# How the mLSTM score stage computes its last diagonal block, and the query storage that went with it

A Trainium2 kernel in Tile, reviewed for correctness before it was run.

## The reference

~~~python
import jax, jax.numpy as jnp
from jax import lax
import numpy as np
D_MODEL = 1024
BATCH = 1
SEQ = 512
DEPTH = 1
DEC_BATCH = 1
DEC_SEQ = 32
PAST_LEN = 128
CHUNK = 64
PLE_DIM = 256
M_HEADS = 4
M_INNER = 2 * D_MODEL
M_HD = M_INNER // M_HEADS
CONV_W = 4
H_EXPAND = 128
H_WIDTH = D_MODEL
H_HEADS = H_WIDTH // H_EXPAND
IN_SIZES = (M_INNER, M_INNER, M_INNER, M_HEADS, M_HEADS, H_WIDTH, H_WIDTH, H_WIDTH, H_WIDTH, D_MODEL, D_MODEL)
N_IN = 3 * M_INNER + 2 * M_HEADS + 4 * H_WIDTH + 2 * D_MODEL
EPS = 1e-6
kernel_name = 'mlstm_hgrn2_gated_stream_step'
def _rmsnorm(x, g):
    xf = x.astype(jnp.float32)
    y = xf * lax.rsqrt(jnp.mean(xf * xf, axis=-1, keepdims=True) + EPS)
    return (y * g.astype(jnp.float32)).astype(x.dtype)
def _head_layernorm(h, g):
    mu = jnp.mean(h, axis=-1, keepdims=True)
    d = h - mu
    y = d * lax.rsqrt(jnp.mean(d * d, axis=-1, keepdims=True) + EPS)
    return y.reshape(h.shape[0], h.shape[1], -1) * g
def _head_rmsnorm(h, g):
    y = h * lax.rsqrt(jnp.mean(h * h, axis=-1, keepdims=True) + EPS)
    return y.reshape(h.shape[0], h.shape[1], -1) * g
def _causal_conv(u, buf, w, b):
    T = u.shape[1]
    xp = jnp.concatenate([buf, u], axis=1)
    y = b + xp[:, 0:T] * w[0]
    for j in range(1, CONV_W):
        y = y + xp[:, j:j + T] * w[j]
    return y, xp[:, -(CONV_W - 1):]
def _to_chunks(a, L):
    a = a.reshape(a.shape[:2] + (a.shape[2] // L, L) + a.shape[3:])
    return jnp.moveaxis(a, 2, 0)
def _from_chunks(a):
    a = jnp.moveaxis(a, 0, 2)
    return a.reshape(a.shape[:2] + (a.shape[2] * a.shape[3],) + a.shape[4:])
def _mlstm_chunk(carry, inp):
    C, n, m = carry
    q, k, v, ig, lf = inp
    L = q.shape[2]
    causal = jnp.tril(jnp.ones((L, L), dtype=bool))
    b = jnp.cumsum(lf, axis=-1)
    logd = jnp.where(causal, b[..., :, None] - b[..., None, :] + ig[..., None, :], -jnp.inf)
    m_prev = b + m[..., None]
    m_t = jnp.maximum(m_prev, jnp.max(logd, axis=-1))
    dmat = jnp.exp(logd - m_t[..., None])
    w_inter = jnp.exp(m_prev - m_t)
    s = jnp.einsum('bhtd,bhsd->bhts', q, k) * dmat
    num = w_inter[..., None] * jnp.einsum('bhed,bhtd->bhte', C, q) + jnp.einsum('bhts,bhse->bhte', s, v)
    den = w_inter * jnp.einsum('bhd,bhtd->bht', n, q) + jnp.sum(s, axis=-1)
    h = num / jnp.maximum(jnp.abs(den), jnp.exp(-m_t))[..., None]
    m_last = m_t[..., -1]
    w_last = jnp.exp(b[..., -1:] - b + ig - m_last[..., None])
    decay = jnp.exp(m_prev[..., -1] - m_last)
    C_new = decay[..., None, None] * C + jnp.einsum('bhs,bhse,bhsd->bhed', w_last, v, k)
    n_new = decay[..., None] * n + jnp.einsum('bhs,bhsd->bhd', w_last, k)
    return (C_new, n_new, m_last), h
def _hgrn_chunk(S, inp):
    q, k, v, lf = inp
    L = q.shape[2]
    causal = jnp.tril(jnp.ones((L, L), dtype=bool))[:, :, None]
    g = jnp.cumsum(lf, axis=2)
    dec = jnp.exp(jnp.where(causal, g[:, :, :, None, :] - g[:, :, None, :, :], -jnp.inf))
    a = jnp.einsum('bhtc,bhtsc,bhsc->bhts', q, dec, k)
    o = jnp.einsum('bhtc,bhce->bhte', q * jnp.exp(g), S) + jnp.einsum('bhts,bhse->bhte', a, v)
    g_last = g[:, :, -1:, :]
    S_new = jnp.exp(g_last[:, :, 0, :])[..., None] * S + jnp.einsum('bhsc,bhse->bhce', k * jnp.exp(g_last - g), v)
    return S_new, o
def _mlstm(q, k, v, ig, lf, C, n, m):
    L = min(CHUNK, q.shape[2])
    xs = (_to_chunks(q, L), _to_chunks(k, L), _to_chunks(v, L), _to_chunks(ig, L), _to_chunks(lf, L))
    (C, n, m), h = lax.scan(_mlstm_chunk, (C, n, m), xs)
    return _from_chunks(h), C, n, m
def _hgrn(q, k, v, lf, S):
    L = min(CHUNK, q.shape[2])
    xs = (_to_chunks(q, L), _to_chunks(k, L), _to_chunks(v, L), _to_chunks(lf, L))
    S, o = lax.scan(_hgrn_chunk, S, xs)
    return _from_chunks(o), S
def _split_points():
    pts, acc = [], 0
    for s in IN_SIZES[:-1]:
        acc += s
        pts.append(acc)
    return pts
def _trunk(x, p, conv0, C0, n0, m0, S0, norm_g, w_in, b_ig, b_fg, conv_w, conv_b, w_qm, w_km,
           mnorm_g, m_skip, w_brm, hgrn_lb, hnorm_g, w_brh, w_out, w_ple, w_pg, final_g):
    f32 = jnp.float32
    B_, T, _ = x.shape
    lb_all = jnp.cumsum(jax.nn.softmax(hgrn_lb.astype(f32), axis=0), axis=0)
    h = x
    convs, Cs, ns, ms, Ss = [], [], [], [], []
    for l in range(DEPTH):
        xn = _rmsnorm(h, norm_g[l])
        proj = xn @ w_in[l]
        u, v_m, z_m, ig_pre, fg_pre, q_h, f_h, i_h, g_h, ga, gb = jnp.split(proj, _split_points(), axis=-1)
        c, conv_new = _causal_conv(u, conv0[l].astype(u.dtype), conv_w[l], conv_b[l])
        c = jax.nn.silu(c).astype(f32)
        ch = c.reshape(B_, T, M_HEADS, M_HD)
        qm = jnp.einsum('bthd,hde->bhte', ch, w_qm[l].astype(f32))
        km = jnp.einsum('bthd,hde->bhte', ch, w_km[l].astype(f32)) * (M_HD ** -0.5)
        vm = v_m.astype(f32).reshape(B_, T, M_HEADS, M_HD).transpose(0, 2, 1, 3)
        ig = (ig_pre.astype(f32) + b_ig[l].astype(f32)).transpose(0, 2, 1)
        lf = jax.nn.log_sigmoid(fg_pre.astype(f32) + b_fg[l].astype(f32)).transpose(0, 2, 1)
        hm, C_new, n_new, m_new = _mlstm(qm, km, vm, ig, lf, C0[l].astype(f32), n0[l].astype(f32), m0[l].astype(f32))
        hm = _head_layernorm(hm.transpose(0, 2, 1, 3), mnorm_g[l].astype(f32))
        hm = (hm + m_skip[l].astype(f32) * c) * jax.nn.silu(z_m.astype(f32))
        ya = hm.astype(x.dtype) @ w_brm[l]
        lb = lb_all[l]
        f_lin = f_h.astype(f32)
        lfh = jnp.log(lb + (1.0 - lb) * jax.nn.sigmoid(f_lin))
        kh = (1.0 - lb) * jax.nn.sigmoid(-f_lin)
        qh = jax.nn.silu(q_h.astype(f32))
        to_heads = lambda a: a.reshape(B_, T, H_HEADS, H_EXPAND).transpose(0, 2, 1, 3)
        oh, S_new = _hgrn(to_heads(qh), to_heads(kh), to_heads(i_h.astype(f32)), to_heads(lfh), S0[l].astype(f32))
        oh = _head_rmsnorm(oh.transpose(0, 2, 1, 3), hnorm_g[l].astype(f32)) * jax.nn.silu(g_h.astype(f32))
        yb = oh.astype(x.dtype) @ w_brh[l]
        y = jax.nn.sigmoid(ga) * ya + jax.nn.sigmoid(gb) * yb
        h = h + y @ w_out[l]
        h = h + jax.nn.sigmoid(h @ w_pg[l]) * (p[l] @ w_ple[l])
        convs.append(conv_new); Cs.append(C_new); ns.append(n_new); ms.append(m_new); Ss.append(S_new)
    out = _rmsnorm(h, final_g)
    return out, jnp.stack(convs), jnp.stack(Cs), jnp.stack(ns), jnp.stack(ms), jnp.stack(Ss)
def setup_inputs(seed: int = 0) -> dict:
    key = jax.random.key(seed)
    ks = jax.random.split(key, 32)
    nrm = lambda k, s, sc: jax.random.normal(k, s, jnp.float32) * sc
    return {
        'x_prompt': nrm(ks[0], (BATCH, SEQ, D_MODEL), 1.0),
        'x_sample': nrm(ks[1], (DEC_BATCH, DEC_SEQ, D_MODEL), 1.0),
        'state_conv': nrm(ks[2], (DEPTH, DEC_BATCH, CONV_W - 1, M_INNER), 1.0),
        'state_mlstm_C': nrm(ks[3], (DEPTH, DEC_BATCH, M_HEADS, M_HD, M_HD), 0.05),
        'state_mlstm_n': nrm(ks[4], (DEPTH, DEC_BATCH, M_HEADS, M_HD), 0.05),
        'state_mlstm_m': nrm(ks[5], (DEPTH, DEC_BATCH, M_HEADS), 1.0),
        'state_hgrn': nrm(ks[6], (DEPTH, DEC_BATCH, H_HEADS, H_EXPAND, H_EXPAND), 0.1),
        'p_prompt': nrm(ks[7], (DEPTH, BATCH, SEQ, PLE_DIM), 1.0),
        'p_sample': nrm(ks[8], (DEPTH, DEC_BATCH, DEC_SEQ, PLE_DIM), 1.0),
        'norm_g': 1.0 + nrm(ks[9], (DEPTH, D_MODEL), 0.1),
        'w_in': nrm(ks[10], (DEPTH, D_MODEL, N_IN), D_MODEL ** -0.5),
        'b_ig': nrm(ks[11], (DEPTH, M_HEADS), 0.1),
        'b_fg': jnp.linspace(3.0, 6.0, M_HEADS)[None, :] + nrm(ks[12], (DEPTH, M_HEADS), 0.1),
        'conv_w': nrm(ks[13], (DEPTH, CONV_W, M_INNER), CONV_W ** -0.5),
        'conv_b': nrm(ks[14], (DEPTH, M_INNER), 0.02),
        'w_qm': nrm(ks[15], (DEPTH, M_HEADS, M_HD, M_HD), M_HD ** -0.5),
        'w_km': nrm(ks[16], (DEPTH, M_HEADS, M_HD, M_HD), M_HD ** -0.5),
        'mnorm_g': 1.0 + nrm(ks[17], (DEPTH, M_INNER), 0.1),
        'm_skip': 1.0 + nrm(ks[18], (DEPTH, M_INNER), 0.1),
        'w_brm': nrm(ks[19], (DEPTH, M_INNER, D_MODEL), M_INNER ** -0.5),
        'hgrn_lb': nrm(ks[20], (DEPTH + 1, H_WIDTH), 0.1),
        'hnorm_g': 1.0 + nrm(ks[21], (DEPTH, H_WIDTH), 0.1),
        'w_brh': nrm(ks[22], (DEPTH, H_WIDTH, D_MODEL), H_WIDTH ** -0.5),
        'w_out': nrm(ks[23], (DEPTH, D_MODEL, D_MODEL), D_MODEL ** -0.5),
        'w_ple': nrm(ks[24], (DEPTH, PLE_DIM, D_MODEL), PLE_DIM ** -0.5),
        'w_pg': nrm(ks[25], (DEPTH, D_MODEL, D_MODEL), D_MODEL ** -0.5),
        'final_g': 1.0 + nrm(ks[26], (D_MODEL,), 0.1),
    }
def reference(x_prompt, x_sample, state_conv, state_mlstm_C, state_mlstm_n, state_mlstm_m, state_hgrn,
              p_prompt, p_sample, norm_g, w_in, b_ig, b_fg, conv_w, conv_b, w_qm, w_km, mnorm_g, m_skip,
              w_brm, hgrn_lb, hnorm_g, w_brh, w_out, w_ple, w_pg, final_g):
    f32 = jnp.float32
    B_ = x_prompt.shape[0]
    conv0 = jnp.zeros((DEPTH, B_, CONV_W - 1, M_INNER), x_prompt.dtype)
    C0 = jnp.zeros((DEPTH, B_, M_HEADS, M_HD, M_HD), f32)
    n0 = jnp.zeros((DEPTH, B_, M_HEADS, M_HD), f32)
    m0 = jnp.zeros((DEPTH, B_, M_HEADS), f32)
    S0 = jnp.zeros((DEPTH, B_, H_HEADS, H_EXPAND, H_EXPAND), f32)
    y_prompt, conv_p, C_p, n_p, m_p, S_p = _trunk(
        x_prompt, p_prompt, conv0, C0, n0, m0, S0, norm_g, w_in, b_ig, b_fg, conv_w, conv_b, w_qm, w_km,
        mnorm_g, m_skip, w_brm, hgrn_lb, hnorm_g, w_brh, w_out, w_ple, w_pg, final_g)
    y_sample, conv_s, C_s, n_s, m_s, S_s = _trunk(
        x_sample, p_sample, state_conv, state_mlstm_C, state_mlstm_n, state_mlstm_m, state_hgrn,
        norm_g, w_in, b_ig, b_fg, conv_w, conv_b, w_qm, w_km,
        mnorm_g, m_skip, w_brm, hgrn_lb, hnorm_g, w_brh, w_out, w_ple, w_pg, final_g)
    return (y_prompt, y_sample, conv_p, C_p, n_p, m_p, S_p, conv_s, C_s, n_s, m_s, S_s)
_drawn_inputs = setup_inputs
def setup_inputs(seed=0):
    import zlib
    import numpy as np
    out = dict(_drawn_inputs(seed))
    spreads = {}
    factors = {'state_hgrn': 8.0, 'm_skip': 3.442}
    for name, (base, spread) in spreads.items():
        noise = np.random.default_rng([zlib.crc32(name.encode()), seed]).standard_normal(out[name].shape)
        drawn = base * np.exp(spread * noise) if base else spread * noise
        out[name] = __import__('jax').numpy.asarray(drawn.astype(out[name].dtype))
    for name, factor in factors.items():
        out[name] = (out[name] * factor).astype(out[name].dtype)
    return out
~~~

## The kernel before

This version deadlocked:

~~~text
DeadlockException: Deadlock detected!
Tile emc_8198 (needed by I-8201, InstMemset from kernel.py::900) is waiting for a slot of tag 'emc' (without tag= or offset=, a tile's tag is its name) of pool 'tp' (bufs=2); all of that tag's slots are held by emc_4066, emc_6193.
Tile den_8197 (needed by I-8200, InstMemset from kernel.py::899) is waiting for a slot of tag 'den' (without tag= or offset=, a tile's tag is its name) of pool 'tp' (bufs=2); all of that tag's slots are held by den_4065, den_6192.
Tile stat_8196 (needed by I-8199, InstMemset from kernel.py::898) is waiting for a slot of tag 'stat' (without tag= or offset=, a tile's tag is its name) of pool 'tp' (bufs=2); all of that tag's slots are held by stat_4064, stat_6191.
Tile at0_9218 (needed by I-9219, InstMemset from kernel.py::1316) is waiting for a slot of tag 'bc' of pool 'tp' (bufs=2); all of that tag's slots are held by bc2_5055, bc3_7182.
Tile ws322_3570 (needed by I-3571, InstTensorTensor from kernel.py::372) is waiting for a slot of tag 'wu' of pool 'wp' (bufs=5); all of that tag's slots are held by ws120_3301, ws122_3487, ws220_3303, ws222_3489, ws320_3419.
[cut]
~~~

Parts that the change does not touch are left out, as marked.

~~~python
from contextlib import ExitStack, nullcontext
import numpy as np
import concourse.bass as bass
import concourse.tile as tile
from concourse import mybir
from concourse._compat import with_exitstack
F32 = mybir.dt.float32
F32R = mybir.dt.float32r
I32 = mybir.dt.int32
U8 = mybir.dt.uint8
AF = mybir.ActivationFunctionType
ALU = mybir.AluOpType
AX = mybir.AxisListType
P = 128
D = 1024
KD = D // P
NS = 32
NP = 512
T = NS + NP
TH = T // 2
MH = 4
HD = 512
KH = HD // P
HH = 8
NB = NP // P
VW = HD + 4
VH = VW // 2
EPS = 1e-6
NEG = -1e30
HB = NP // 2 + NS
LEVELS = (1, 2, 4, 8, 16, 32, 64)
GAP = 20
QUADS = P // NS
STEPS = (2, 3, 3, 3, 3, 3, 3)
SLOT = 550
NSLOT = 22
NEVAC = 12
WP = 512
NRAW = 8
NSUM = 5
LEAD = 3
NPIECE = 5
AHEAD = 3
GW = 64
GN = 36
SCRATCH = 1024
RAWAHEAD = 4
WQ = 256
BRCONV = 2
EARLY = 8
WARM = 8
U3AT = 1
LASTBR = 2
WSPLIT = 256
U5, U7, U4, U6 = range(4)
TAIL = (5, 4)
V_FG, V_CW, V_CB, V_MG, V_SK, V_LB, V_HG, V_CS, V_GV = 0, 8, 72, 88, 104, 120, 136, 144, 192
NV = 195
@with_exitstack
def hybrid_step(ctx: ExitStack, tc: tile.TileContext, a, o):
    nc = tc.nc
    V, S, G, PE = nc.vector, nc.scalar, nc.gpsimd, nc.tensor
    cp = ctx.enter_context(tc.tile_pool(name="cp", bufs=1))
    wp = ctx.enter_context(tc.tile_pool(name="wp", bufs=NPIECE))
    xp = ctx.enter_context(tc.tile_pool(name="xp", bufs=KD // 2))
    sp = ctx.enter_context(tc.tile_pool(name="sp", bufs=NSLOT))
    tp = ctx.enter_context(tc.tile_pool(name="tp", bufs=2))
    pa = ctx.enter_context(tc.tile_pool(name="pa", bufs=2, space=bass.MemoryType.PSUM))
    dr = ctx.enter_context(tc.tile_pool(name="dr", bufs=1, space=bass.MemoryType.DRAM))
    pd = ctx.enter_context(tc.tile_pool(name="pd", bufs=4, space=bass.MemoryType.PSUM))
    def slot(name, dt=F32):
        return sp.tile([P, SLOT], dt, tag="s", name=name)
    def eslot(name, dt=F32):
        return sp.tile([P, SLOT], dt, tag="e", name=name, bufs=NEVAC)
    def small(name, shape, dt=F32, bufs=2, tag=None):
        return tp.tile(shape, dt, tag=tag or name, name=name, bufs=bufs)
    def two(ap):
        return ap.rearrange("p (a b) -> p a b", a=2)
    def phalves(name):
        return [pd.tile([P, 512], F32, tag="h", name=f"{name}{b}") for b in range(2)]
    def half(b):
        return slice(b * TH, (b + 1) * TH)
    def paux(name):
        return pa.tile([P, 2, 512], F32, tag="a", name=name)
    def split(src, name):
        hi, lo = slot(name + "h", F32R), slot(name + "l", F32R)
        S.copy(hi[:, :T], src)
        V.tensor_tensor(lo[:, :T], src, hi[:, :T].bitcast(F32), ALU.subtract)
        return hi, lo
    def pair_tile(name, ring):
        t = xp.tile([P, 2 * T], F32R, tag=f"x{ring}", name=name)
# ... lines 92 to 97 left out
    def raw_piece(src, name):
        raw = wp.tile([P, WP], F32, tag="wr", name=name, bufs=NRAW)
# ... lines 100 to 102 left out
    def split_piece(raw, name, cols=WP, chunk=WP, eng=V):
        hi = wp.tile([P, WP], F32R, tag="wh", name=name + "h")
        lo = wp.tile([P, WP], F32R, tag="wl", name=name + "l")
# ... lines 106 to 114 left out
    def gate_weight(src, name):
# ... lines 116 to 118 left out
        for i, tag in enumerate(("wh", "wl")):
            t = wp.tile([P, WP], F32R, tag=tag, name=f"{name}{i}")
# ... lines 121 to 151 left out
    vec = cp.tile([P, NV], F32, name="vec")
# ... lines 153 to 157 left out
    NF = 3
# ... lines 159 to 169 left out
    ident = cp.tile([P, P], F32, name="ident")
    pick(ident, ALU.not_equal, 0, 1, -1, 0.0, 1.0)
    ones = cp.tile([P, 2], F32, name="ones")
    G.memset(ones, 1.0)
    zero4 = cp.tile([P, 4], F32, name="zero4")
    G.memset(zero4, 0.0)
    one4 = cp.tile([P, 4], F32, name="one4")
# ... lines 177 to 236 left out
    uo = cp.tile([P, 16, 2, 3], F32, name="uo")
    ya_d = dr.tile([KD, P, T], F32, name="ya_d")
    ya = []
    st8 = [dict(ub=[], cc=[], cs=[], vt=[], z=[]) for _ in range(MH)]
    cmask = cp.tile([P, P], F32, name="cmask")
    pick(cmask, ALU.is_ge, 0, -1, 1, 0.0, NEG)
    anti = cp.tile([P, P], F32, name="anti")
    pick(anti, ALU.not_equal, 1 - P, 1, 1, 0.0, 1.0)
    cmask3 = cp.tile([3 * NS, NS], F32, name="cmask3")
    vone = cp.tile([3 * NS, 4], F32, name="vone")
# ... lines 247 to 249 left out
    def masks():
        t = cp.tile([P, T], F32, tag="lm", name="lmask")
# ... lines 252 to 254 left out
    def xf_sums(k):
        ring = f"x{int(k in (1, 2))}"
        h = xp.tile([P, 4, TH], F32R, tag=ring, name=f"xfh{k}")
        l = xp.tile([P, 4, TH], F32R, tag=ring, name=f"xfl{k}")
        u = cp.tile([P, T], F32, tag="lm", name=f"xu{k}")
        x11, x12 = u[:, one], u[:, other]
        x21, x22 = (tp.tile([P, TH], F32, tag="half", name=f"xv{k}{b}", bufs=3) for b in range(2))
# ... lines 262 to 323 left out
    class Two:
# ... lines 325 to 334 left out
        def sum_tile(self, name):
            self.sums[name] = wp.tile([P, WP], F32, tag="wu", name=f"w{name}{self.unit}", bufs=NSUM)
# ... lines 337 to 413 left out
        def keep(self, name, ps):
            t = tp.tile([P, TH], F32, tag="half", name=f"{name}{self.unit}", bufs=3)
# ... lines 416 to 453 left out
    ALONE, HEAD, NEXT, PAIR = (0, 1, 2, 3), (0, 3, 1, 6, 5, 9, 11), (0, 3, 5, 6, 8, 9, 11), (0, 1, 5, 4, 6, 9, 10)
# ... lines 455 to 516 left out
    def conv_first(ft, ub):
        G.tensor_copy(uo[:, ft, 0, :], ub[:, 547:550])
        G.tensor_copy(uo[:, ft, 1, :], ub[:, 32:35])
        cv = slot(f"cv{ft}")
        S.activation(cv[:, :547], ub[:, :547], AF.Identity, scale=vcol(V_CW + 4 * ft), bias=vcol(V_CB + ft))
        return cv
# ... lines 523 to 527 left out
    def conv_silu(ft, cv):
        c = slot(f"c{ft}")
        S.activation(c[:, :NS], cv[:, :NS], AF.Silu)
        S.activation(c[:, NS:T], cv[:, 35:547], AF.Silu)
        return c
    def conv(h):
        t = st8[h]
        ft = h * KH + len(t["cc"])
        ub = t["ub"][len(t["cc"])]
        cv = conv_first(ft, ub)
        conv_rest(ft, ub, cv)
        c = conv_silu(ft, cv)
        t["cc"].append(c)
        t["cs"].append(split(c[:, :T], f"cs{ft}"))
    def fill(h):
        def value(f, t):
            st8[h]["vt"][f] = t
        def gate(f, t):
            act = S.activation(t[:, :T], t[:, :T], AF.Silu)
            st8[h]["z"][f] = (t, act)
        def gate_one(f, acc):
            z = eslot(f"z{h}{f}")
            for b in range(2):
                with tc.high_priority():
                    out = V.tensor_copy(z[:, b * TH : (b + 1) * TH], acc[b][:, :TH])
            st8[h].setdefault("copies", []).append(out)
            act = S.activation(z[:, :T], z[:, :T], AF.Silu)
            st8[h]["z"][f] = (z, act)
        def inner_tile(f):
            ub = conv_tile((h + 1) * KH + f)
            return ub, conv_parts(ub)
        def inner(f, ub):
            st8[h + 1]["ub"][f] = ub
            if f == 0:
                conv(h + 1)
        st8[h]["z"] = [None] * KH
        todo = []
        if h:
            st8[h]["vt"] = [None] * KH
            todo += [pair("v", f, 16 + h * KH + f, lambda f: plain(eslot(f"vt{h}{f}")), value) for f in (0, 2)]
            todo += [pair("z", f, 32 + h * KH + f, lambda f: plain(eslot(f"z{h}{f}")), gate) for f in (0, 2)]
        else:
            todo += [One(("z", f), 32 + f, TH, lambda acc, f=f: gate_one(f, acc)) for f in range(KH)]
        if h + 1 < MH:
            st8[h + 1]["ub"] = [None] * KH
            todo += [pair("u", f, (h + 1) * KH + f, inner_tile, inner) for f in (0, 2)]
        return todo
    def stage_gates(fg, ig):
        e, bl, *rr, m, em = (slot(f"row{i}")[:MH, :T] for i in range(KD))
        lf = wl = e
        nm = m
        ct = tp.tile([P, T + NS], F32, tag="bc", name="rst")
        rst = ct[:MH, :T]
        ct = tp.tile([P, T + NS], F32, tag="bc", name="d0")
        d0 = ct[:MH, :T]
        S.activation(fg, fg, AF.Identity, bias=gv[:, 1:2])
        yield
        V.scalar_tensor_tensor(e, fg, -1.0, fg, ALU.mult, ALU.min)
        S.activation(e, e, AF.Exp)
        S.activation(e, e, AF.Ln, bias=1.0)
        yield
        V.scalar_tensor_tensor(lf, fg, 0.0, e, ALU.min, ALU.subtract)
        G.memset(rst, 1.0)
        G.memset(rst[:, 0:1], 0.0)
        G.memset(rst[:, NS:T:P], 0.0)
        V.tensor_tensor_scan(bl, rst, lf, 0.0, ALU.mult, ALU.add)
        V.scalar_tensor_tensor(rr[0], ig, gv[:, 0:1], bl, ALU.add, ALU.subtract)
        G.memset(d0, 0.0)
        ble = lambda b: bl[:, NS + b * P + P - 1 : NS + b * P + P]
        for b in range(1, NB):
            V.tensor_copy(d0[:, NS + b * P : NS + b * P + 1], ble(b - 1))
        V.tensor_tensor_scan(m[:, :NS], d0[:, :NS], rr[0][:, :NS], gv[:, 2:3], ALU.add, ALU.max)
        V.tensor_tensor_scan(m[:, NS:], d0[:, NS:], rr[0][:, NS:], 0.0, ALU.add, ALU.max)
        V.tensor_tensor(em, bl, m, ALU.add)
        mo = small("mo", [MH, 2])
        V.tensor_copy(mo[:, 0:1], em[:, T - 1 : T])
        V.tensor_copy(mo[:, 1:2], em[:, NS - 1 : NS])
        for i in range(1, NB):
            for b in range(NB - i):
                c = slice(NS + b * P, NS + (b + 1) * P)
                V.tensor_scalar(rr[i][:, c], rr[i - 1][:, c], ble(b + i - 1), None, ALU.add)
        wir = small("wir", [MH, NS], bufs=1)
        V.tensor_scalar(nm, m, -1.0, None, ALU.mult)
        yield
        S.activation(em, em, AF.Exp, scale=-1.0)
        S.activation(wir, nm[:, :NS], AF.Exp, bias=gv[:, 2:3])
        for b in range(NB):
            c = slice(NS + b * P, NS + (b + 1) * P)
            S.activation(wl[:, c], rr[NB - 1 - b][:, c], AF.Exp, bias=nm[:, T - 1 : T])
        S.activation(wl[:, :NS], rr[0][:, :NS], AF.Exp, bias=nm[:, NS - 1 : NS])
        nm_d = dr.tile([MH, T + NS], F32, name="nm_d")
        nc.scalar.dma_start(nm_d[:, :T], nm)
        nc.scalar.dma_start(nm_d[:, T:], wir)
        nc.scalar.dma_start(o["m"], mo)
        r3s = []
        r3t = small("r3", [MH, 3, 3 * NS], bufs=1, tag="kws")
        for i, r in enumerate((rr[0], wl, em)):
            r3 = r3t[:, i]
            G.tensor_copy(
                r3.rearrange("p (o t) -> p o t", o=3), r[:, :NS].rearrange("p (o t) -> p o t", o=1).to_broadcast([MH, 3, NS])
            )
            r3s.append(r3)
        yield nm_d, rr, wl, em, r3s
    def stage_cols(rr, wl, em, r3s):
        pc = paux("cols")
        srcs = [(rr[i], b) for i in range(NB) for b in range(NB - i)] + [(wl, b) for b in range(NB)] + [(em, b) for b in range(NB)]
        for i, (r, b) in enumerate(srcs):
            PE.transpose(pc[:, 0, 4 * i : 4 * i + 4], r[:, NS + b * P : NS + (b + 1) * P], ident[:MH, :MH])
        for i, r in enumerate(r3s):
            PE.transpose(pc[: 3 * NS, 1, 4 * i : 4 * i + 4], r, ident[:MH, :MH])
        col = cp.tile([P, 18, MH], F32, name="col")
        V.tensor_copy(col.rearrange("p a b -> p (a b)"), pc[:, 0, :72])
        cols = cp.tile([3 * NS, 3, MH], F32, name="cols")
        V.tensor_copy(cols.rearrange("p a b -> p (a b)"), pc[: 3 * NS, 1, :12])
        combo = {}
        for i in range(NB):
            for b in range(NB - i):
                combo[(b, b + i)] = len(combo)
        return col, cols, combo
    def stage_decay(h):
        bc = tp.tile([P, T + NS], F32, tag="bc", name=f"bc{h}")
        nc.sync.dma_start(bc, nm_d[h : h + 1, :].to_broadcast([P, T + NS]))
        d01 = [slot(f"dm{h}0"), slot(f"dm{h}1")]
        d2 = slot(f"dm{h}2")
        dj = [d01[0][:, 0:512], d01[1][:, 0:384], d2[:, 0:256], d2[:, 256:384]]
        ds = d2[: 3 * NS, 384 : 384 + NS]
        for j in range(NB):
            V.tensor_tensor(dj[j][:, :P], bc[:, NS + j * P : NS + (j + 1) * P], cmask, ALU.add)
        V.tensor_tensor(ds, bc[: 3 * NS, :NS], cmask3, ALU.add)
        for j in range(NB):
            for i in range(j, NB):
                d = dj[j][:, (i - j) * P : (i - j + 1) * P]
                src = d if i == j else bc[:, NS + i * P : NS + (i + 1) * P]
                S.activation(d, src, AF.Exp, bias=col[:, combo[(j, i)], h : h + 1])
        decayed = S.activation(ds, ds, AF.Exp, bias=cols[:, 0, h : h + 1])
        wi = cp.tile([P, NS], F32, name=f"wi{h}")
        G.tensor_copy(wi, bc[:, T : T + NS])
        st8[h].update(dj=dj, ds=ds, wi=wi, decayed=decayed)
    def triple(src, name, after=None):
        t = small(name, [P, KH, 3, NS], bufs=1)
        for f in range(KH):
            with tc.issue_after(after.ins) if after is not None else nullcontext():
                last = G.tensor_copy(t[:, f], src[f][:, :NS].rearrange("p (o t) -> p o t", o=1).to_broadcast([P, 3, NS]))
        return t.rearrange("p f o t -> p f (o t)"), last
    def stage_k(h):
        cs = st8[h]["cs"]
        kf, ks = [], []
        for u in range(2):
            w = st8[h].pop("wk", None) or weight(a["w_km"][h, u], f"wk{h}{u}", eng=V if h else G)
            for f in range(2):
                acc = dense(w, f * P, 256, P, cs, f"k{h}{u}{f}")
                t = eslot(f"kf{h}{u}{f}")
                for b in range(2):
                    read = S.mul(t[:, half(b)], acc[b], HD**-0.5)
                if u == 0:
                    first = read
                kf.append(t)
                kh, kl = slot(f"kh{h}{u}{f}", F32R), slot(f"kl{h}{u}{f}", F32R)
                S.copy(kh[:, :NP], t[:, NS:T])
                V.tensor_tensor(kl[:, :NP], t[:, NS:T], kh[:, :NP].bitcast(F32), ALU.subtract)
                ks.append((kh, kl))
        ksm, copied = triple(kf, "ksm")
        st8[h].update(kf=kf, ks=ks, ksm=ksm, copied=copied)
        return first
    def stage_q(h, u):
        t = st8[h]
        if u == 0:
            t.update(qs=[], qr=slot(f"qr{h}"), qf=small("qf", [P, KH * NS]), qw=small("qw", [P, KH, 2, NS], F32R))
        with tc.high_priority() if u and not h else nullcontext():
            w = t.pop("wq", None) or weight(a["w_qm"][h, u], f"wq{h}{u}")
        for f in range(2):
            acc = dense(w, f * P, 256, P, t["cs"], f"q{h}{u}{f}")
            i = u * 2 + f
            qh, ql = [eslot(f"q{n}{h}{i}", F32R) for n in "hl"] if h else pair_tile(f"q{i}", 1)
            S.copy(t["qf"][:, i * NS : (i + 1) * NS], acc[0][:, :NS])
            S.copy(t["qr"][:, i * P : (i + 1) * P], acc[1][:, TH - P :])
            for b in range(2):
                with tc.high_priority():
                    read = S.copy(qh[:, half(b)], acc[b])
                    low = V.tensor_tensor(ql[:, half(b)], acc[b], qh[:, half(b)].bitcast(F32), ALU.subtract)
            t["qs"].append((qh, ql))
        if u:
            with tc.issue_after(read.ins):
                S.activation(small("silu", [1, 2]), ident[:1, :2], AF.Silu)
        return low
    def stage_scores(h):
        dj, ds, wi, ks, ksm, qs, qf, qw = (st8[h][k] for k in ("dj", "ds", "wi", "ks", "ksm", "qs", "qf", "qw"))
        kf, qr = st8[h]["kf"], st8[h]["qr"]
        for i in range(KH):
            qt = small("qt", [P, NS])
            G.tensor_tensor(qt, qf[:, i * NS : (i + 1) * NS], wi, ALU.mult)
            G.tensor_copy(qw[:, i, 0], qt)
            G.tensor_tensor(qw[:, i, 1], qt, qw[:, i, 0].bitcast(F32), ALU.subtract)
        sh2, sl2 = slot(f"sh2{h}", F32R), slot(f"sl2{h}", F32R)
        st = []
        for j in range(NB):
            pn = paux(f"sc{h}{j}")
            n = NP - j * P
            for f in range(KH):
                if j == NB - 1:
                    PE.matmul(
                        pn[:, 0, :n], kf[f][:, T - P : T], qr[:, f * P : (f + 1) * P], start=(f == 0), stop=(f == KH - 1)
                    )
                    continue
                for i, (x, y) in enumerate(((0, 0), (0, 1), (1, 0))):
                    PE.matmul(
                        pn[:, 0, :n],
                        ks[f][x][:, j * P : (j + 1) * P],
                        qs[f][y][:, NS + j * P : T],
                        start=(f == 0 and i == 0),
                        stop=(f == KH - 1 and i == 2),
                    )
            with tc.high_priority():
                V.tensor_tensor(dj[j], pn[:, 0, :n], dj[j], ALU.mult)
            if j < 2:
                sh, sl = slot(f"sh{h}{j}", F32R)[:, :n], slot(f"sl{h}{j}", F32R)[:, :n]
            else:
                sh, sl = (x[:, (j - 2) * 256 : (j - 2) * 256 + n] for x in (sh2, sl2))
            with tc.high_priority():
                S.copy(sh, dj[j])
                low = V.tensor_tensor(sl, dj[j], sh.bitcast(F32), ALU.subtract)
            st.append((sh, sl))
        pn = paux(f"scs{h}")
        for f in range(KH):
            PE.matmul(
                pn[: 3 * NS, 0, :NS],
                ksm[:, f],
                qf[:, f * NS : (f + 1) * NS],
                start=(f == 0),
                stop=(f == KH - 1),
            )
        dss = small("dss", [3 * NS, NS], F32R)
        V.tensor_tensor(ds, pn[: 3 * NS, 0, :NS], ds, ALU.mult)
        V.tensor_copy(dss, ds)
        V.tensor_tensor(dss[2 * NS :], ds[2 * NS :], dss[2 * NS :].bitcast(F32), ALU.subtract)
        st8[h].update(st=st, dss=dss)
        return low
    def memory(h, f, kw, vv, pool=paux):
        pn = pool(f"C{h}{f}")
        pn = pn if isinstance(pn, list) else [pn[:, 0], pn[:, 1]]
        for b in range(NB):
            for j, (x, y) in enumerate(((0, 0), (0, 1), (1, 0))):
                for g in range(2):
                    PE.matmul(
                        pn[g][:, :VH],
                        kw[b][x][:, f * P : (f + 1) * P],
                        vv[b][y][:, g * VH : (g + 1) * VH],
                        start=(b == 0 and j == 0),
                        stop=(b == NB - 1 and j == 2),
                    )
            if b < NB - 1:
                yield
        co = eslot(f"Co{h}{f}")
        with tc.high_priority():
            for g in range(2):
                S.copy(co[:, g * VH : (g + 1) * VH], pn[g][:, :VH])
        nc.sync.dma_start(o["Cp"][h, f], co[:, :VW])
        yield
    def memory_halves(h, f, kw, vv, pn):
        co = eslot(f"Co{h}{f}")
        for g in range(2):
            c = slice(g * VH, (g + 1) * VH)
            for b in range(NB):
                for j, (x, y) in enumerate(((0, 0), (0, 1), (1, 0))):
                    PE.matmul(
                        pn[g][:, :VH],
                        kw[b][x][:, f * P : (f + 1) * P],
                        vv[b][y][:, c],
                        start=(b == 0 and j == 0),
                        stop=(b == NB - 1 and j == 2),
                    )
            S.copy(co[:, c], pn[g][:, :VH])
            (nc.sync, nc.scalar)[g].dma_start(o["Cp"][h, f][:, c], co[:, c])
    kv_d = dr.tile([2 * NB, 2, P, VW], F32, name="kv_d")
    def mchain(h, pump):
        t = st8[h]
        kf, ksm, wi = t["kf"], t["ksm"], t["wi"]
        kw = []
        for b in range(NB):
            yield 4 if h else 1
            pt = paux(f"kt{h}{b}")
            for f in range(KH):
                PE.transpose(pt[:, 0, f * P : (f + 1) * P], kf[f][:, NS + b * P : NS + (b + 1) * P], ident)
            kh, kl = slot(f"kwh{h}{b}", F32R), slot(f"kwl{h}{b}", F32R)
            wc = col[:, 10 + b, h : h + 1]
            with tc.high_priority():
                S.mul(kh[:, :HD], pt[:, 0, :], wc)
                V.scalar_tensor_tensor(kl[:, :HD], pt[:, 0, :], wc, kh[:, :HD].bitcast(F32), ALU.mult, ALU.subtract)
            kw.append((kh, kl))
        yield 4 if h else 1
        pt = paux(f"kts{h}")
        for f in range(KH):
            PE.transpose(pt[: 3 * NS, 0, f * P : (f + 1) * P], ksm[:, f], ident)
        kws = small("kws", [3 * NS, HD], F32R, bufs=1)
        wc = cols[:, 1, h : h + 1]
        with tc.high_priority():
            S.mul(kws, pt[: 3 * NS, 0, :], wc)
            lo = slice(2 * NS, 3 * NS)
            V.scalar_tensor_tensor(kws[lo], pt[lo, 0, :], wc[lo], kws[lo].bitcast(F32), ALU.mult, ALU.subtract)
        c0 = [eslot(f"c0{h}{f}") for f in range(KH)]
        for f in range(KH):
            nc.sync.dma_start(c0[f][:, :VW], a["C0"][h, f])
        def old(f):
            new = eslot if f < 2 else slot
            ch, cl = new(f"c0h{h}{f}", F32R), new(f"c0l{h}{f}", F32R)
            with tc.high_priority():
                S.copy(ch[:, :VW], c0[f][:, :VW])
                V.tensor_tensor(cl[:, :VW], c0[f][:, :VW], ch[:, :VW].bitcast(F32), ALU.subtract)
            return ch, cl
        if h:
            yield max(0, max(pump.when["v", f] for f in range(KH)) - pump.done)
        vt = t["vt"]
        vv = []
        for b in range(NB):
            yield 1
            pt = paux(f"vt{h}{b}")
            for f in range(KH):
                PE.transpose(pt[:, 0, f * P : (f + 1) * P], vt[f][:, NS + b * P : NS + (b + 1) * P], ident)
            if b < 2:
                vhl = sp.tile([P, 2, SLOT], F32R, tag="d", name=f"vhl{h}{b}", bufs=2)
                vh, vl = vhl[:, 0], vhl[:, 1]
            else:
                vh, vl = slot(f"vh{h}{b}", F32R), slot(f"vl{h}{b}", F32R)
            with tc.high_priority():
                S.copy(vh[:, :HD], pt[:, 0, :])
                V.tensor_tensor(vl[:, :HD], pt[:, 0, :], vh[:, :HD].bitcast(F32), ALU.subtract)
            G.tensor_copy(vh[:, HD:VW], one4)
            G.tensor_copy(vl[:, HD:VW], zero4)
            vv.append((vh, vl))
        yield 1
        pt = paux(f"vts{h}")
        vsm, copied = triple(vt, "vsm", t["copied"])
        for f in range(KH):
            PE.transpose(pt[: 3 * NS, 0, f * P : (f + 1) * P], vsm[:, f], ident)
        vs = small("vs", [3 * NS, VW], F32R, bufs=1)
        with tc.high_priority():
            S.copy(vs[:, :HD], pt[: 3 * NS, 0, :])
        G.tensor_copy(vs[:, HD:VW], vone)
        lo = slice(NS, 2 * NS)
        with tc.high_priority():
            low = V.tensor_tensor(vs[lo, :HD], pt[lo, 0, :], vs[lo, :HD].bitcast(F32), ALU.subtract)
        if h == 0:
            with tc.issue_after(low.ins):
                for k in (1, 2):
                    xf[k] = xf_sums(k)
        yield 4
        olds = [old(0), old(1)]
        def new_memory(f, g):
            pn = pd.tile([P, 512], F32, tag="h", name=f"Cs{h}{f}{g}")
            v = slice(g * VH, (g + 1) * VH)
            PE.matmul(pn[:, :VH], kws[:, f * P : (f + 1) * P], vs[:, v], start=True, stop=True)
            with tc.high_priority():
                V.scalar_tensor_tensor(c0[f][:, v], c0[f][:, v], wi[:, NS - 1 : NS], pn[:, :VH], ALU.mult, ALU.add)
            if g:
                nc.sync.dma_start(o["Cs"][h, f], c0[f][:, :VW])
        parts = [(f, g) for f in range(KH) for g in range(2)]
        if h == MH - 1:
            for b in range(NB):
                for i in range(2):
                    nc.sync.dma_start(kv_d[b, i, :, :HD], kw[b][i][:, :HD].bitcast(F32))
                    nc.sync.dma_start(kv_d[NB + b, i, :, :VW], vv[b][i][:, :VW].bitcast(F32))
        else:
            for f in range(KH):
                for _ in memory(h, f, kw, vv):
                    pass
                new_memory(*parts.pop(0))
        st, dss, qw = (t[k] for k in ("st", "dss", "qw"))
        stt = small("stat", [P, NB + 1, 2])
        den = small("den", [P, NB + 1])
# ... lines 897 to 909 left out
        def sample():
            pn = paux(f"nm{h}{NB}")
            for f in (0, 1, 3, 2):
                ch, cl = olds[f]
                last = f == 2
                for g in range(2):
# ... lines 916 to 919 left out
                    for m, x in (low, both) if last else (both, low):
                        PE.matmul(
                            pn[: m * NS, g, :VH],
                            qw.rearrange("p f o t -> p (f o t)")[:, 2 * f * NS : (2 * f + m) * NS],
                            (ch, cl)[x][:, v],
                            start=(f == 0 and x == 0),
                            stop=(last and x == 0),
                        )
            ysm = slot(f"y{h}{NB}")
            with tc.high_priority():
                S.copy(two(ysm[:, :VW]), pn[:, :, :VH])
                yl = slot(f"yl{h}")
                S.copy(two(yl[:NS, :VW]), pn[NS : 2 * NS, :, :VH])
                V.tensor_tensor(ysm[:NS, :VW], ysm[:NS, :VW], yl[:NS, :VW], ALU.add)
                numbers(NB, NS, ysm)
            return ysm
        for i in range(NB):
# ... lines 937 to 939 left out
            for j in range(i + 1):
# ... lines 941 to 949 left out
                if parts and i and (h == MH - 1 or i > 1):
                    new_memory(*parts.pop(0))
            y = slot(f"y{h}{i}")
            with tc.high_priority():
                S.copy(two(y[:, :VW]), pn[:, :, :VH])
# ... lines 955 to 994 left out
    def stage_br(h):
        hs = st8[h]["hs"]
        for u in range(4):
            w = weight(a["w_brm"][h, u], f"wbm{h}{u}")
            for f in range(2):
# ... lines 1000 to 1008 left out
                nc.sync.dma_start(ya_d[u * 2 + f], y)
            if h + 1 < MH and len(st8[h + 1]["cc"]) < KH:
                conv(h + 1)
        st8[h].clear()
        return made[f"wbm{h}31"][1]
    lb, lc = cp.tile([P, HH], F32, name="lb"), cp.tile([P, HH], F32, name="lc")
# ... lines 1015 to 1043 left out
    with tc.manual_schedule(engines={mybir.EngineType.Activation, mybir.EngineType.DVE, mybir.EngineType.PE}):
# ... lines 1045 to 1056 left out
        for k in range(KD):
# ... lines 1058 to 1064 left out
            if k == 1:
                load(KD - 2)
                load(KD - 1)
            sqk = slot(f"r0q{k}")[:, :T]
            if k not in (0, 2):
                S.activation(sqk, t[:, :T], AF.Square)
# ... lines 1071 to 1094 left out
        steps(acc[3], w3, range(U3AT, KD))
        rb = slot("rb")
        S.copy(rb[:, NS:T], pb[:, 0, :])
        S.copy(rb[:, :NS], pb[:, 1, :NS])
        conv_scale(uin[0])
        def norm(k):
            t = xt[k]
            V.scalar_tensor_tensor(t[:, :T], t[:, :T], t[:, T : T + 1], rb[:, :T], ALU.mult, ALU.mult)
            xh = cp.tile([P, T], F32R, name=f"xh{k}")
            xl = cp.tile([P, T], F32R, name=f"xl{k}")
# ... lines 1105 to 1113 left out
        for k in range(KD):
            both = ((GW + GN, x0[k][0]), (GN, x0[k][1]))
            for m, xx in both if k < KD - 1 else both[::-1]:
                for b in range(2):
# ... lines 1118 to 1123 left out
                    )
        fg = slot("fg")[:MH, :T]
        ig = slot("ig")[:MH, :T]
        wv = [weight(a["w_in"][16], "wv0", eng=G, chunk=WSPLIT)]
        norm_low(0)
# ... lines 1129 to 1161 left out
        def silu():
            f = len(cc)
            cc.append(conv_silu(f, cv[f]))
            hi, lo = slot(f"cs{f}h", F32R), slot(f"cs{f}l", F32R)
            S.copy(hi[:, :T], cc[f][:, :T])
            cs.append((hi, lo))
# ... lines 1168 to 1187 left out
        pump.prepare(3)
        st8[0]["wk"] = weight(a["w_km"][0, 0], "wk00", eng=G)
        values_out()
        next(gates)
    with tc.manual_schedule(engines={mybir.EngineType.PE}):
        for h in range(MH):
            if h:
                stage_decay(h)
            else:
                st8[0].update(vt=vt, cc=cc, cs=cs)
                pump.to(EARLY)
                with tc.issue_after(st8[0]["copies"][0].ins):
                    next(gates)
            stage_k(h)
            if h == 0:
                st8[0]["wq"] = weight(a["w_qm"][0, 0], "wq00")
                with tc.issue_after(made["wq001"][0].ins), tc.issue_after(made["wk011"][1].ins):
                    *_, (nm_d, *rows) = gates
            stage_q(h, 0)
            if h == 0:
                col, cols, combo = stage_cols(*rows)
                stage_decay(h)
                lower_bounds = hgrn_bounds(st8[0]["decayed"])
            low = stage_q(h, 1)
            if h == 0:
# ... lines 1213 to 1231 left out
    NA = NP // 2
# ... lines 1233 to 1241 left out
    def units():
        def both(h):
            if "both" not in hs[h]:
                t = sp.tile([P, 2, SLOT], F32, tag="d", name=f"hkq{h}", bufs=2)
                hs[h].update(both=(t[:, 0], t[:, 1]), pair=t)
            return hs[h]["both"]
        def forget(h, raw):
# ... lines 1249 to 1254 left out
            S.mul(kk[:, :T], kk[:, :T], lcc)
            hs[h].update(tf=tf, kk=kk, kq=raw)
        def query(h, qq):
            tf, kk, kq = (hs[h][k] for k in ("tf", "kk", "kq"))
# ... lines 1259 to 1264 left out
            V.tensor_tensor(kq[:, :T], q0[:, :T], kk[:, :T], ALU.mult)
            hs[h].update(q0=q0, qq=qq)
        def value_tile(h):
            t = eslot(f"hi{h}")
# ... lines 1269 to 1274 left out
        def gate(h, t):
            sg = slot(f"sg{h}")
            S.activation(sg[:, :T], t[:, :T], AF.Sigmoid)
            V.tensor_tensor(t[:, :T], t[:, :T], sg[:, :T], ALU.mult)
            hs[h]["gg"] = t
        def merge_a(f, t):
            S.activation(t[:, :T], t[:, :T], AF.Sigmoid)
            y = slot(f"ya{f}")[:, :T]
            nc.sync.dma_start(y, ya_d[f])
            gated.append(V.tensor_tensor(y, y, t[:, :T], ALU.mult))
# ... lines 1285 to 1288 left out
        for h in range(HH):
            yield Two(
                [
                    (("q", h), 48 + h, lambda h=h: plain(both(h)[1]), lambda t, h=h: query(h, t)),
                    (("f", h), 56 + h, lambda h=h: plain((slot if h else eslot)(f"kq{h}")), lambda t, h=h: forget(h, t)),
                ],
                h > 0,
# ... lines 1296 to 1312 left out
    def chain(h):
        tf, kk, q0, qq, kq, ii = (hs[h][k] for k in ("tf", "kk", "q0", "qq", "kq", "ii"))
        at = tp.tile([P, NA + P], F32, tag="bc", name=f"at{h}")
# ... lines 1316 to 1322 left out
        for li, c in enumerate(LEVELS):
            smp = li == QUADS
            n = HB if smp else NA
            km = tp.tile([P, NA], F32, tag="vs", name=f"km{h}{c}", bufs=1)
# ... lines 1327 to 1345 left out
            if smp:
                PE.matmul(pn[:, 0, NA:HB], kk[:, NA : NA + P], qq[:, csmp], start=True, stop=True)
                ks, qs = (snap[:, i].rearrange("p l t -> p (l t)") for i in range(2))
                PE.matmul(pn[:, 1, :P], ks, qs, start=True, stop=True)
            nb, na = (HB if c < NS else NA) // (2 * c), NA // (2 * c)
            tb, ta = told[:, : 2 * nb], told[:, told.shape[-1] - 2 * na :]
# ... lines 1352 to 1389 left out
        aa = tp.tile([P, 2, 2, P], F32, tag="kws", name=f"aa{h}", bufs=1)
# ... lines 1391 to 1398 left out
        osb = small("osb", [P, P])
        kit = small("kit", [P, 2, P], tag="qw")
        kts, its = kit[:, 0], kit[:, 1]
        s0 = small("s0", [P, P], tag="qf")
        nc.sync.dma_start(s0, a["S0"][h])
        for n, src, dst, dss in ((0, ii, it, its), (2, kk, kt, kts)):
# ... lines 1405 to 1437 left out
        nc.sync.dma_start(o["Sp"][h], sb[:, (NB - 1) * P : NP])
        sn = small("sn", [P, P], tag="qf")
        V.scalar_tensor_tensor(sn, s0, tsmp, pu[:, 1, :P], ALU.mult, ALU.add)
        nc.sync.dma_start(o["Ss"][h], sn)
# ... lines 1442 to 1466 left out
        V.tensor_scalar(osb, osb, hr[:, NB : NB + 1], None, ALU.mult)
        hs[h].update(ov=ov, osb=osb)
    def finish(h):
        ov, osb, gg = (hs[h][k] for k in ("ov", "osb", "gg"))
# ... lines 1471 to 1474 left out
        g = vcol(V_HG + h)
        ob = slot(f"ob{h}")
        V.scalar_tensor_tensor(ob[:, NS:T], pt[:, 0, :], g, gg[:, NS:T], ALU.mult, ALU.mult)
        V.scalar_tensor_tensor(ob[:, :NS], pt[:, 1, P - NS : P], g, gg[:, :NS], ALU.mult, ALU.mult)
# ... lines 1479 to 1494 left out
    for k in range(2):
        t = slot(f"p{k}")
        with tc.issue_after(gated[-3].ins):
            nc.sync.dma_start(t[:, :T], a["pT"][k])
# ... lines 1499 to 1523 left out
    for f in range(KD):
        t = slot(f"h1{f}")
        nc.sync.dma_start(t[:, :T], a["xT"][f, :, :T])
        w = weight(a["w_out"][f], f"wo{f}")
# ... lines 1528 to 1535 left out
    def pg_unit(b, f):
        c = slice(b * TH, (b + 1) * TH)
        w = weight(a["w_pg"][f], f"wp{b}{f}")
        ps = pd.tile([P, 512], F32, tag="h", name=f"pg{b}{f}")[:, :TH]
# ... lines 1540 to 1547 left out
        V.tensor_tensor(h1[f][:, c], h1[f][:, c], t[:, :TH], ALU.add)
        q = slot(f"r1q{b}{f}")[:, :TH]
        S.activation(q, h1[f][:, c], AF.Square)
        if f:
# ... lines 1552 to 1605 left out
def kernel(**inputs):
# ... lines 1607 to 1657 left out
    ins = {k: nc.dram_tensor("in_" + k, v.shape, mybir.dt.from_np(v.dtype), kind="ExternalInput").ap() for k, v in arrays.items()}
    res = {k: nc.dram_tensor("out_" + k, s, F32, kind="ExternalOutput").ap() for k, s in outs.items()}
# ... lines 1660 to 1677 left out
~~~

## The change

The change returns the last 128×128 block of the mLSTM score matrix to the scheme the other blocks use: three float32r products of split keys and split queries, accumulated in one PSUM group. The separate fp32 copy of the last 128 query columns, `qr`, is no longer kept, so each head takes one buffer fewer from the 22-slot working pool. This is meant to remove the slot shortage that stopped the previous version from scheduling.

~~~diff
--- before.py
+++ after.py
@@ -691,17 +691,16 @@
         return first
     def stage_q(h, u):
         t = st8[h]
         if u == 0:
-            t.update(qs=[], qr=slot(f"qr{h}"), qf=small("qf", [P, KH * NS]), qw=small("qw", [P, KH, 2, NS], F32R))
+            t.update(qs=[], qf=small("qf", [P, KH * NS]), qw=small("qw", [P, KH, 2, NS], F32R))
         with tc.high_priority() if u and not h else nullcontext():
             w = t.pop("wq", None) or weight(a["w_qm"][h, u], f"wq{h}{u}")
         for f in range(2):
             acc = dense(w, f * P, 256, P, t["cs"], f"q{h}{u}{f}")
             i = u * 2 + f
             qh, ql = [eslot(f"q{n}{h}{i}", F32R) for n in "hl"] if h else pair_tile(f"q{i}", 1)
             S.copy(t["qf"][:, i * NS : (i + 1) * NS], acc[0][:, :NS])
-            S.copy(t["qr"][:, i * P : (i + 1) * P], acc[1][:, TH - P :])
             for b in range(2):
                 with tc.high_priority():
                     read = S.copy(qh[:, half(b)], acc[b])
                     low = V.tensor_tensor(ql[:, half(b)], acc[b], qh[:, half(b)].bitcast(F32), ALU.subtract)
@@ -711,9 +710,8 @@
                 S.activation(small("silu", [1, 2]), ident[:1, :2], AF.Silu)
         return low
     def stage_scores(h):
         dj, ds, wi, ks, ksm, qs, qf, qw = (st8[h][k] for k in ("dj", "ds", "wi", "ks", "ksm", "qs", "qf", "qw"))
-        kf, qr = st8[h]["kf"], st8[h]["qr"]
         for i in range(KH):
             qt = small("qt", [P, NS])
             G.tensor_tensor(qt, qf[:, i * NS : (i + 1) * NS], wi, ALU.mult)
             G.tensor_copy(qw[:, i, 0], qt)
@@ -723,13 +721,8 @@
         for j in range(NB):
             pn = paux(f"sc{h}{j}")
             n = NP - j * P
             for f in range(KH):
-                if j == NB - 1:
-                    PE.matmul(
-                        pn[:, 0, :n], kf[f][:, T - P : T], qr[:, f * P : (f + 1) * P], start=(f == 0), stop=(f == KH - 1)
-                    )
-                    continue
                 for i, (x, y) in enumerate(((0, 0), (0, 1), (1, 0))):
                     PE.matmul(
                         pn[:, 0, :n],
                         ks[f][x][:, j * P : (j + 1) * P],
~~~

## The check

The check is the build for the chip, then a run in the instruction-level simulator with its race detector on. The run must end, and the outputs must be finite and agree with the reference within bounds. The ways it can end:

A. it passes
B. a data race: two accesses to the same memory (SBUF, PSUM or DRAM) that nothing orders, a PSUM bank conflict among them
C. a semaphore race: a wait that different increments can meet, or an increment or clear that is not ordered with a wait and can change what the wait sees
D. deadlock or hang: instructions wait on each other for ever, whether the build finds the cycle, the simulator stops, or the run times out
E. NaN or inf turns up in an output or on the way
F. wrong values: finite, but they differ from the reference by more than the check allows
G. a read of memory that was never written or still holds another tile's data, or an access out of bounds
H. the build refuses the kernel: no space, an operand or instruction that the hardware rules do not allow, or a check of the builder such as low-precision accumulation
I. the chip stops the program with an error

## The review, before the run

**Slots of tag "s" (22), the riskiest resource.** The old report lets the blockage be placed. `bc2` and `bc3` hold the `bc` slots, so `bc0` and `bc1` were released and head 1's `stage_decay` had finished. The oldest stuck weight sums have suffixes 20 and 22, which fit the `v` pairs of head 1 (`16 + h * KH + f`). PE runs in program order, so it stopped before those units, in head 1's k, q or score stage.

Count "s" there, assuming `cc` lives until the skip term:
- `cc` holds 4.
- `cs` holds 8 until the last q `dense`.
- `dm10..dm12` hold 3 until the scores.
- `kh`/`kl` want 8.

The sum is 23 against 22, so the last `kl` must wait for `cs`.

In the old code the first q evacuation also wrote `qr`, another "s" tile. With the pool full, that copy could not run and its accumulator in `pd` (4 buffers, 2 per output) could not be released. The q matmuls then stalled and `cs` was never freed, which closes a cycle.

After the change, q evacuation for `h >= 1` writes only `eslot` tiles and `qf`. Four `kf` plus eight `qh`/`ql` make 12, equal to `NEVAC`. PE can finish q, `cs` frees eight slots, the last `kl` is written and the scores proceed.

In the score stage `cc` 4 + `ks` 8 + `dm` 3 + `sh`/`sl` 6 gives 21, which fits. In `mchain`, `cc` 4 + `sh`/`sl` 6 + `kw` 8 + `vh`/`vl` for b = 2, 3 (4) gives exactly 22 until the memory products release `kw`. That is tight, but `qr` was already dead there, so the change does not worsen it.

**Head 0.** The gate rows, `cs`, `cc` and `ks` together exceed 22, so some `ks` writes must come after `stage_cols` releases rows. The old run got through this with `qr` present. Removing one tile only relaxes it.

**New reads for j = 3.** `ks[f][x][:, 384:512]` lies inside `kh[:, :NP]` and `kl[:, :NP]`, which are written in full. `qs[f][y][:, 416:544]` lies inside the two `half(b)` writes covering 0..544. Nothing unwritten is read. For head 0 the queries are `pair_tile` halves of width `T`, so the bounds hold there too.

**PSUM group.** `start=(f == 0 and i == 0)` and `stop=(f == KH - 1 and i == 2)` occur once each over 12 matmuls into `pn[:, 0, :128]`, within one bank. No other group is open in that `paux` tile. The first matmul opens the group, as the Trainium skill's PSUM page requires.

**Layout and scale.** The stationary operand is k and the moving operand is q, the same orientation as before. `kh`/`kl` split the already scaled `kf`, so `HD**-0.5` is still applied once. `dj[3]` is 128 wide and matches `n`.

**Numerics.** The omitted low-by-low product is also omitted for blocks 0 to 2, so the last block gains the same error class as its neighbours.

**Lifetimes and leftovers.** `ks` and `qs` live one block longer, and Tile orders their release after the new PE reads. `kf` is still used by `triple` and the transposes. No visible reader of `qr` remains: both writes and the read in `stage_scores` are gone. Semaphores are all generated by Tile, and no manual dependency named a `qr` instruction.

**Least trust.** The slot schedule of heads 1 to 3 and the HGRN part that follows deserves the least trust. Several pools run exactly full, the old report is cut, and much of that code is not shown. A second independent shortage could have been hidden behind the first. The visible evidence fits `qr` as the sole cause.

Chances: A 0.76, B 0.02, C 0.01, D 0.13, E 0.01, F 0.03, G 0.015, H 0.02, I 0.005.

Forecast: A

## The result

The version passed the check. It also gave the right result on a Trainium2 chip.

## Why

The old and new versions differ only in the printed hunks. The old one deadlocked in the build and the new one passed, so something in those hunks closed the cycle. The hunks do several things at once: they drop the "s" tile `qr`, drop one evacuation copy per query output tile (four per head), and replace four fp32 products by twelve. No run separates them. The slot account below is the likeliest explanation, not a measured one.

**Where the old run stood.** The numbers in the report can be put in code order. `stat` and `bc` alternate: `stat_4064`, `bc2_5055`, `stat_6191`, `bc3_7182`, `stat_8196`, then `at0_9218`. So the three `stat` tiles belong to heads 1, 2 and 3. Two held buffers for heads 1 and 2 mean that head 0's had been released, so head 0 got through with `qr` present. `bc1` had been released as well, so head 1's `stage_decay` had been read out and its three `dm` tiles had been written. The stuck sums carry units 20 and 22, which match head 1's value pairs in `16 + h * KH + f`. PE follows code order, so it had stopped at or before those units.

**The likely cycle.** In head 1, `cc` 4, `cs` 8, `dm` 3 and `kh`/`kl` 8 ask for 23 of the 22 "s" slots, so the last `kl` waits until `cs` is freed. In code order the `kl` writes come first, then `qr`, then the last query `dense` that ends the use of `cs`. In the old code `S.copy(t["qr"][:, i * P : (i + 1) * P], acc[1][:, TH - P :])` therefore waited behind `kl`. The accumulators it reads stayed held, PE ran out of `pd` buffers (`bufs=4`), and `cs` was never released.

In the new code the query evacuation writes `qf` and, for head 1, only `eslot` tiles. `kf` 4 plus `qh`/`ql` 8 equals `NEVAC = 12`. The accumulators drain, `cs` is freed, and the last `kl` gets its slot. Putting `qh` and `ql` in `slot` would rebuild the same wait (not run).

**The new reads.** For j = 3 the stationary slice is `ks[f][x][:, j * P : (j + 1) * P]`, columns 384 to 511, inside `kh[:, :NP]`. The moving slice `qs[f][y][:, NS + j * P : T]` is columns 416 to 543, inside the two `half(b)` writes. `n` is 128 and matches `dj[3]`. Indexing the keys with an added `NS`, as the old fp32 branch did through `kf[f][:, T - P : T]`, would have read columns 512 to 543, which `ks` never has written (not run).

**The PSUM group.** The flags `start=(f == 0 and i == 0)` and `stop=(f == KH - 1 and i == 2)` each hold once over twelve products. Had `start` tested only `f == 0`, on a chip each of the first three products would restart the sum, and the first two would be lost (not run).

**Numerics.** The last block now omits the low-by-low term exactly as blocks 0 to 2 do. The check and the chip both accepted the result.

**Not settled.** The report is cut and prints no waiter on tag "s", so the `qr` wait is deduced. PE may also have stopped slightly later than the query stage, among the first transposes of head 1's `mchain`. The change in cost from four products to twelve is not reported.

## On a chip

The Trainium skill's page "PSUM — Partial Sum Buffer" says data and written bits persist from one kernel to the next. The code's `start=(f == 0 and i == 0)` opens the changed group afresh, and the reported chip run was right; its timing is not shown.

## The review in hindsight

The forecast of A was right. The deciding step was "After the change, q evacuation for `h >= 1` writes only `eslot` tiles and `qf`": it showed that the accumulators no longer depend on the full "s" pool, so the `cs` tiles can be released. The count of 23 against 22 supplied the reason why a single extra tile mattered. The bounds for j = 3 and the start and stop counts were also correct.

One count is incomplete. The review says that `mchain` comes to "exactly 22", but `inner` calls `conv(h + 1)` when f is 0, and that call takes `cv`, `c` and two `cs` tiles from the same tag. `old(f)` takes "s" slots too for f of 2 and 3. Whether these overlap `kw` depends on when the pump runs and on lines left out. The total was therefore not a closed bound; the pass shows that the schedule copes, but the arithmetic given does not prove it.

The statement that "The visible evidence fits `qr` as the sole cause" is fair as worded. No run isolates `qr` from the other edits.

## What to carry to other kernels

When a pool runs full, ask of each tile that an accumulator's evacuation writes whether its slot can only come free after later matmuls of the same in-order engine; if so, count whether the accumulators still free reach as far as those matmuls, since the cycle closes when they run out first. When a special case is folded back into a common loop, check its slices against what the common buffers had written, and count that start and stop each hold once per group. Place the tiles of a deadlock report in code order by their numbers before counting, because memsets and loads may have taken slots far ahead of the stuck engine.
